# Transformer layer with RWKV mixing, differential attention and gated feed-forward

A Trainium2 kernel in Tile, and a series of changes to it. Each change is traced through the code, then its result is given.

The kernel runs one layer over T = 640 columns, 512 prompt tokens and eight streams of 16 tokens, with features on the 128 partitions. The mixing stage is written as Python generators, such as `rwkv`, `attention`, `attn_prompt` and `ada`, which `Interleave` steps by estimated engine times, so that TensorE, VectorE, ScalarE and GpSimd work of several tasks is interleaved. Tasks ask for PSUM banks with `yield 1` or a larger count, and hand over to one another through conditions on `fl`; semaphores for tile accesses are generated automatically. Large matrix products split fp32 operands into two fp16 parts and accumulate three products in PSUM. After the output projection, the feed-forward works through eight sections of pairs, forms seven half-size products for most blocks, and adds the down-projection into `f`.

## The inputs

The reference program's inputs, by name, type and shape:

~~~text
x_prompt: float32 [1, 512, 2048]
x_sample: float32 [8, 16, 2048]
c_prompt: float32 [1, 2048]
c_sample: float32 [8, 2048]
cache_k: float32 [1, 8, 512, 8, 128]
cache_v: float32 [1, 8, 512, 8, 128]
state_wkv: float32 [1, 8, 16, 64, 64]
state_shift: float32 [1, 8, 3328]
state_ffn_conv: float32 [1, 8, 2, 11264]
w_ada: float32 [1, 2048, 12288]
b_ada: float32 [1, 12288]
g_pre_mix: float32 [1, 2048]
g_post_mix: float32 [1, 2048]
g_pre_ffn: float32 [1, 2048]
g_post_ffn: float32 [1, 2048]
w_in: float32 [1, 2048, 6400]
lam_q1: float32 [1, 64]
lam_k1: float32 [1, 64]
lam_q2: float32 [1, 64]
lam_k2: float32 [1, 64]
g_subln: float32 [1, 128]
mu_shift: float32 [1, 3328]
w0: float32 [1, 1024]
w_w2: float32 [1, 64, 1024]
a0: float32 [1, 1024]
w_a2: float32 [1, 64, 1024]
w_g2: float32 [1, 128, 1024]
k_k: float32 [1, 1024]
k_a: float32 [1, 1024]
r_k: float32 [1, 16, 64]
ln_x_w: float32 [1, 1024]
ln_x_b: float32 [1, 1024]
w_out: float32 [1, 2048, 2048]
w_up: float32 [1, 2048, 11264]
w_conv_ffn: float32 [1, 3, 11264]
w_down: float32 [1, 5632, 2048]
~~~

## The kernel

This version passes the check below. Parts that the changes do not touch are left out, as marked.

~~~python
import math
from contextlib import ExitStack
import concourse.bass as bass
import concourse.tile as tile
from concourse import mybir
from concourse._compat import with_exitstack
F32 = mybir.dt.float32
F16 = mybir.dt.float16
I32 = mybir.dt.int32
AF = mybir.ActivationFunctionType
ALU = mybir.AluOpType
AX = mybir.AxisListType
P = 128
D = 2048
KD = 16
TP = 512
NS = 8
TS = 16
T = TP + NS * TS
HN = ((0, 384), (384, 640))
HF = ((320, 640), (0, 320))
HL = ((256, 640), (0, 256))
DFF = 5632
NPAIR = DFF // P
SECS = (6, 6, 6, 6, 6, 4, 4, 6)
HT = T // 2
NPE = 3
NP0 = 1
WS = 2
WO = 2
WH = 4
YI = 5
RING = 4
NE = 2
EPS = 1e-6
GN_EPS = 64e-5
SW = 64.0
SH = 16.0
INV = 1.0 / (SW * SH)
XG = 2
NKW = 10
PF = ((), (1, 3, 5), (1, 3, 5))
PQ = ((3, 6), (), range(8), range(8), range(0, 8, 2))
PA = (0, 2, 4, 6)
YP = (range(0, KD, 2), (0, 2, 5, 7, 10, 12, 15))
W0 = (16.0, 20.0)
IW = (3.5, 4.0, 3.5, 3.5)
TCX = dict(schedule_with_timeline_sim=True)
LAM_INIT = 0.8 - 0.6 * math.exp(-0.3 * 0)
C_DEC = math.exp(-0.5)
V_BADA = 0
V_GPM = 96
V_GPO = 112
V_GPF = 128
V_GPOF = 144
V_MU = 160
V_W0 = 186
V_A0 = 194
V_KK = 202
V_KA = 210
V_RK = 218
V_LNW = 226
V_LNB = 234
V_GSUB = 242
NV = V_GSUB + 1
C_BONE = 0
C_MP = 128
C_MS = 192
C_SM = 256
C_NEG = 258
C_LM = 514
C_E16 = 516
NC = 532
C_ST = NC
C_DP = 0
C_DS = 64
C_SEL = 144
NST = 153
C_ID = NC + NST
# ... lines 80 to 109 left out
class Interleave:
    SLACK = (0.4, 0.4, 0.4, 0.4)
    class Task:
        def __init__(self, gen, prio, t):
            self.gen, self.prio, self.t, self.want, self.held, self.send = gen, prio, t, None, [], None
    def __init__(self):
# ... lines 116 to 122 left out
        self.busy_pump = False
    def start(self, banks):
        self.on = True
        self.free_at = {b: 0.0 for b in banks}
        self.pinned = set()
    def off(self):
        self.on = False
    def pe(self, cost):
        self.clk += cost
        if self.cur:
            self.cur.t = self.clk + 0.2
    def op(self, e, cost):
# ... lines 135 to 143 left out
        if self.cur:
            self.cur.t = s + cost + 0.12
    def wait(self, us):
        if self.cur:
            self.cur.t = max(self.cur.t, self.clk) + us
    def spawn(self, gen, prio, t=None):
        if t is None:
            t = self.cur.t if self.cur else self.clk
        self.tasks.append(self.Task(gen, prio, t))
        self.tasks.sort(key=lambda z: z.prio)
    def take(self):
        b = min((b for b in self.free_at if b not in self.pinned), key=lambda b: self.free_at[b])
        self.pinned.add(b)
        return b
    def unpin(self, b):
        self.pinned.discard(b)
        self.free_at[b] = self.cur.t if self.cur else self.clk
# ... lines 161 to 202 left out
    def step(self):
        assert self.tasks
        self.pump()
        self.clk += 0.1
    def drain(self, cond):
        while not cond():
            self.step()
@with_exitstack
def layer_kernel(ctx: ExitStack, tc: tile.TileContext, xT, cT, vecs, consts, lamv, wada1, wada2,
# ... lines 212 to 215 left out
    def nm(s):
        uid[0] += 1
        return f"{s}_{uid[0]}"
    S = Interleave()
    MUL, ADD, SUB = ALU.mult, ALU.add, ALU.subtract
    def free(o):
        n = 1
        for d in o.shape[1:]:
            n *= d
        return n
    def mm(out, lhsT, rhs, start, stop):
        nc.tensor.matmul(out, lhsT, rhs, start=start, stop=stop, skip_group_check=True)
        n = free(out)
        if rhs.dtype == F16:
            S.pe(n / 2400 + 0.002)
        else:
            m = out.shape[0]
            S.pe(max(64, n) * 4 / 2400 / (4 if m <= 32 else 2 if m <= 64 else 1) + 0.005)
    def tpe(out, in_):
        nc.tensor.transpose(out, in_, ident)
        S.pe(0.08)
    def act(out, in_, func, scale=1.0, bias=0.0, accum=None):
        if accum is None:
            nc.scalar.activation(out, in_, func, scale=scale, bias=bias)
        else:
            nc.scalar.activation(out, in_, func, scale=scale, bias=bias, accum_out=accum)
        S.op("A", free(out) * 0.838e-3 + 0.09)
        if S.cur:
            S.cur.t += 0.13
    def tt(out, a, b, op):
        nc.vector.tensor_tensor(out, a, b, op)
        S.op("V", free(out) * 1.04e-3 + 0.07)
    def pt(out, a, b, op):
        nc.gpsimd.tensor_tensor(out, a, b, op)
        S.op("P", free(out) * 2.16e-3 + 0.13)
    def ts(out, a, s1, s2=None, op0=ALU.mult, op1=None):
        if op1 is None:
            nc.vector.tensor_scalar(out, a, s1, None, op0)
        else:
            nc.vector.tensor_scalar(out, a, s1, s2, op0, op1)
        S.op("V", free(out) * 0.55e-3 + 0.07)
    def stt(out, a, s, b, op0, op1):
        nc.vector.scalar_tensor_tensor(out, a, s, b, op0, op1)
        S.op("V", free(out) * 1.04e-3 + 0.07)
    def cpy(out, a, psum=False):
        nc.vector.tensor_copy(out, a)
        S.op("V", free(out) * (1.04e-3 if psum else 0.55e-3) + 0.07)
    def rec(out, a):
        nc.vector.reciprocal(out, a)
        S.op("V", free(out) * 6.5e-3 + 0.07)
    def rmax(out, a):
        nc.vector.reduce_max(out, a, axis=AX.X)
        S.op("V", free(a) * 1.04e-3 + 0.07)
    def rsum(out, a):
        nc.vector.reduce_sum(out, a, axis=AX.X)
        S.op("V", free(a) * 1.04e-3 + 0.07)
    def tp(out, a):
        nc.vector.transpose(out=out, in_=a)
        S.op("V", free(out) * 1.04e-3 + 0.07)
    cp = ctx.enter_context(tc.tile_pool(name="cp", bufs=1))
    dr = ctx.enter_context(tc.tile_pool(name="dr", bufs=1, space=bass.MemoryType.DRAM))
    pp = ctx.enter_context(tc.tile_pool(name="pp", bufs=1, space=bass.MemoryType.PSUM))
    wp = ctx.enter_context(tc.tile_pool(name="wp", bufs=1))
    ap_ = ctx.enter_context(tc.tile_pool(name="ap", bufs=1))
    def bank(i):
        return pp.tile([P, 512], F32, tag=f"b{i}", name=nm("ps"))
    S.mk = bank
    class Rot:
        def __init__(self, ids):
            self.ids, self.i = ids, 0
        def __call__(self):
            b = bank(self.ids[self.i % len(self.ids)])
            self.i += 1
            return b
    ident = cp.tile([P, P], F32, name="ident")
    ones = cp.tile([P, 1], F32, name="ones")
    ggm = cp.tile([P, KD, 9], F32, name="ggm")
    gsf = cp.tile([P, KD, 9], F32, name="gsf")
    shf = cp.tile([P, KD, 9], F32, name="shf")
    ggf = cp.tile([P, KD, 9], F32, name="ggf")
    mxd = [dr.tile([P, 2, T], F16, name=f"mxd{i}") for i in range(KD)]
    x1d = dr.tile([P, KD, T], F32, name="x1d")
    def split(hl, st, n, sw=SW):
        act(hl[:, 0, :n], st[:, :n], AF.Copy, scale=sw)
        stt(hl[:, 1, :n], st[:, :n], sw, hl[:, 0, :n], MUL, SUB)
    wpools, whpools = [(wp, "ws", WS)], [(wp, WH)]
    def wtile():
        uid[1] += 1
        pool, tag, bufs = wpools[uid[1] % len(wpools)]
        return pool.tile([P, 1024], F32, tag=tag, bufs=bufs, name=nm("ws"))
    def whtile():
        uid[2] += 1
        pool, bufs = whpools[uid[2] % len(whpools)]
        return pool.tile([P, 2, 1024], F16, tag="wh", bufs=bufs, name=nm("wh"))
    def unit(src, n):
        st = wtile()
        nc.sync.dma_start(st[:, :n], src)
        hl = whtile()
        split(hl, st, n)
        return hl
    def gstep(ps, it, rhs, n0, n1, first, last):
        hl, kk, k = it
        n = n1 - n0
# ... lines 319 to 321 left out
        mm(ps[:, :n], wh_, rl, False, False)
        mm(ps[:, :n], wl_, rh, False, last)
    def gemm(ps, order, rhs, n0, n1):
        for i, it in enumerate(order):
            gstep(ps, it, rhs, n0, n1, i == 0, i == len(order) - 1)
            S.pump()
    def rsqrt(out, src, pool, tag):
        shp = list(src.shape)
        y = pool.tile(shp, F32, tag=tag + "y", name=nm("rsy"))
        t = pool.tile(shp, F32, tag=tag + "t", name=nm("rst"))
        hx = pool.tile(shp, F32, tag=tag + "h", name=nm("rsh"))
# ... lines 333 to 339 left out
    def split_act(hl, src, n0, n1):
        act(hl[:, 0, n0:n1], src, AF.Copy)
        tt(hl[:, 1, n0:n1], src, hl[:, 0, n0:n1], SUB)
    def sv(ap2):
        return ap2.rearrange("p (s t) -> p s t", t=TS)
    def sb(v):
        return v.unsqueeze(2).broadcast_to([P, NS, TS])
    hT = ap_.tile([P, KD, 2, T], F16, tag="A", name="hT")
    def rh_h(k, part, n0, n1):
        return hT[:, k, part, n0:n1]
    START = (49, 48, 24, 32, 40)
    mix_pool = ctx.enter_context(ExitStack())
    mc = mix_pool.enter_context(tc.tile_pool(name="mc", bufs=1))
    cst = mc.tile([P, NC], F32, name="cst")
    vec = mc.tile([P, NV], F32, name="vec")
    cta = mc.tile([P, KD, 32], F32, name="cta")
    ssh = mc.tile([P, 26, NS], F32, name="ssh")
    sho = mc.tile([P, 26, 9], F32, name="sho")
    w0h = mc.tile([P, 8], F32, name="w0h")
    a0h = mc.tile([P, 8], F32, name="a0h")
    nkk_v = mc.tile([P, 8], F32, name="nkk_v")
    ka2 = mc.tile([P, 8], F32, name="ka2")
    kb2 = mc.tile([P, 8], F32, name="kb2")
    gsub = mc.tile([P, 1], F32, name="gsub")
    lam = mc.tile([P, 1], F32, name="lam")
    nlam = mc.tile([P, 1], F32, name="nlam")
    dsl = mc.tile([P, 80], F32, name="dsl")
    lpa = mix_pool.enter_context(tc.tile_pool(name="lpa", bufs=1))
    def ext_tile():
        return lpa.tile([P, 1 + TP + NS * (TS + 1)], F32, tag="ext", bufs=3, name=nm("ext"))
    def ext_s(e):
        return e[:, 1 + TP:].rearrange("p (s t) -> p s t", t=TS + 1)
    def ext_mix(pool, e, idx, tag, x=None):
        es = ext_s(e)
        if x is None:
            x = pool.tile([P, T], F32, tag=tag, name=nm(tag))
# ... lines 376 to 392 left out
    with ExitStack() as sx:
        sp = sx.enter_context(tc.tile_pool(name="sp", bufs=1))
        cin = sp.tile([P, KD, 9], F32, name="cin")
        cs0 = sp.tile([P, NST], F32, name="cs0")
        gsm = sp.tile([P, KD, 9], F32, name="gsm")
        shm = sp.tile([P, KD, 9], F32, name="shm")
        lam_in = sp.tile([P, 4, 64], F32, name="lam_in")
        xg = [sp.tile([P, XG, T], F32, name=f"x_{j}") for j in range(KD // XG)]
# ... lines 401 to 412 left out
        cth = sp.tile([P, KD, 9], F32, name="cth")
# ... lines 414 to 416 left out
        acc = sp.tile([P, T], F32, name="sqs")
        for j in range(KD):
            sq = acc if j == 0 else sp.tile([P, T], F32, tag="sq", bufs=3, name=nm("sq"))
# ... lines 420 to 425 left out
        ms = sp.tile([P, 5], F32, name="ms")
        rs = sp.tile([P, 5], F32, name="rs")
        ts(ms, stb[:, 0:5], 1.0 / D, EPS, MUL, ADD)
        rsqrt(rs, ms, sp, "rq")
        rb = sp.tile([P, T], F32, name="rb")
# ... lines 431 to 435 left out
        b1 = sp.tile([P, KD], F32, name="b1")
        g16 = sp.tile([P, KD], F32, name="g16")
# ... lines 438 to 446 left out
        def modulation(j):
            ab = abs_[:, 256 * (j % 2):256 * (j % 2) + 256]
            for a in range(4):
                w = sp.tile([P, 1024], F32, tag="wa", bufs=8, name=nm("wa"))
# ... lines 451 to 454 left out
            asb = sp.tile([P, 256], F32, tag="asb", bufs=2, name=nm("asb"))
# ... lines 456 to 461 left out
        def modulated(j):
            xn = sp.tile([P, T], F32, tag="xn", bufs=2, name=nm("xn"))
            tt(xn, xs[j], rb, MUL)
            hf = sp.tile([P, T], F32, tag="hf", bufs=2, name=nm("hf"))
# ... lines 466 to 469 left out
        def units_of(u):
            for cis in (START[0:2], START[2:4], START[4:5]):
# ... lines 472 to 474 left out
                hl = whtile() if n == 1024 else sp.tile([P, 2, 512], F16, tag="wq", bufs=2, name=nm("wq"))
# ... lines 476 to 506 left out
        lpr = sp.tile([P, 2, 64], F32, name="lpr")
        lsm = sp.tile([P, 2], F32, name="lsm")
        tt(lpr, lam_in[:, 0:4:2, :], lam_in[:, 1:4:2, :], MUL)
        nc.vector.reduce_sum(lsm, lpr, axis=AX.X)
        act(lsm, lsm, AF.Exp)
        stt(lam, lsm[:, 0:1], LAM_INIT, lsm[:, 1:2], ADD, SUB)
        lco = sp.tile([P, 2], F32, name="lco")
        lam1 = sp.tile([P, 1], F32, name="lam1")
        ts(lam1, lam, -1.0, -1.0, MUL, ADD)
        stt(lco[:, 1:2], cst[:, C_LM + 1:C_LM + 2], lam1, ones[:, 0:1], MUL, ADD)
        ts(nlam, lam, -1.0)
        ts(dsl, cs0[:, C_DS:C_DS + 80], lco[:, 1:2])
        sg = lpa.tile([P, 2, T], F16, name="SG")
        tw = lpa.tile([P, 2, T], F16, name="TW")
        def parts_of(hl, x):
            act(hl[:, 0], x, AF.Copy, scale=SH)
            stt(hl[:, 1], x, SH, hl[:, 0], MUL, SUB)
        for ci in START:
# ... lines 525 to 533 left out
            elif ci == 48:
                x = ext_mix(sp, e, ci - 24, "x48")
                act(x[0:64, :], x[0:64, :], AF.Tanh)
                hl = sp.tile([P, 2, T], F16, name="twhl")
# ... lines 538 to 543 left out
    lp = mix_pool.enter_context(tc.tile_pool(name="lp", bufs=1, reuse_waits="tile"))
# ... lines 545 to 566 left out
    HS = (slice(0, 64), slice(64, 128))
    QH = tuple(slice(32 * q, 32 * q + 32) for q in range(4))
    HB = (slice(0, 32), slice(64, 96))
    HK = (slice(32, 64), slice(96, 128))
    HB16 = (slice(0, 16), slice(64, 80))
    NB = 10
    wrow = lp.tile([P, 20], F32, name="wrow")
    nc.vector.memset(wrow, 1.0)
    zer = lp.tile([P, T], F32, tag="pts", name="zer")
    nc.vector.memset(zer, 0.0)
    tds = [dr.tile([2 * NB, 32, 2, 32], F32, name=f"td{i}") for i in range(3)]
# ... lines 578 to 582 left out
    def on_halves(pst, fn):
        for (n0, n1), ps in zip(HN, pst):
            fn(ps[:, :n1 - n0], n0, n1)
    mt_, direct = [], set()
    def mixed(k, n0, n1, src, tile_):
        if mt_:
            direct.add((k, n0))
            split_act(mt_[0][:, k], src, n0, n1)
        else:
            hl = tile_().rearrange("p (u t) -> p u t", u=2)
            split_act(hl, src, 0, n1 - n0)
            nc.gpsimd.dma_start(mxd[k][:, :, n0:n1], hl)
    class Seg:
        def __init__(self):
            self.AR = lp.tile([P, NB, 64], F32, tag="AR", bufs=3, name=nm("AR"))
            self.GB = lp.tile([P, NB, 128], F32, tag="GB", bufs=3, name=nm("GB"))
            self.VT = lp.tile([P, NB, 64], F32, tag="VT", bufs=3, name=nm("VT"))
    def rwkv(c, er, ek, ev):
        if c:
            yield lambda: ("rest", c - 1, 1) in fl
        bk = lp.tile([P, 20, 2, 32], F32, tag="bk", name=nm("bk"))
# ... lines 604 to 611 left out
        lw = lp.tile([P, 3, P], F32, tag="t2", name=nm("lw"))
        nc.sync.dma_start(lw, lora[c])
        L0 = lp.tile([P, T], F32, tag="L0", name=nm("L0"))
        L1 = lp.tile([P, T], F32, tag="L1", name=nm("L1"))
        th = bk[:, :, 0, :]
        nk = lp.tile([P, T], F32, tag="nk", name=nm("nk"))
        t2 = lp.tile([P, T], F32, tag="t2", name=nm("t2"))
        dcol = lp.tile([P, 24], F32, tag="dcol", bufs=2, name=nm("dcol"))
        bo = lp.tile([P, T], F32, tag="bo", bufs=2, name=nm("bo"))
        S.wait(3.0 if c else W0[1])
        wl = lp.tile([P, 3, P], F16, tag="lora", name=nm("lora"))
        wg = lp.tile([P, 2, P], F16, tag="lorg", bufs=2, name=nm("lorg"))
# ... lines 624 to 628 left out
        def lora_mm(ps, z, n0, n1):
            mm(ps, wl[:, z], tw[:, z, n0:n1], True, False)
            mm(ps, wl[HS[z], 2], tw[HS[z], z, n0:n1], False, True)
# ... lines 632 to 653 left out
        sq = lp.tile([P, T], F32, tag="t2", name=nm("sq"))
# ... lines 655 to 659 left out
        nrm = lp.tile([P, 5, 2], F32, tag="nrm", name=nm("nrm"))
# ... lines 661 to 678 left out
        for s in range(2):
# ... lines 680 to 683 left out
            AR, GB, VT = sg_.AR, sg_.GB, sg_.VT
# ... lines 685 to 695 left out
            BT = bk[:, NB * s:NB * s + NB]
            tt(BT, BT, v32(Rc[:, tk]).unsqueeze(2).broadcast_to([P, NB, 2, 32]), MUL)
            BT = BT.rearrange("p b u t -> p b (u t)")
# ... lines 699 to 707 left out
            gd = dr.tile([2 * NB, 32, 32], F32, tag="gd", bufs=3, name=nm("gd"))
# ... lines 709 to 740 left out
    def inverse(c, s, gd):
        GB, VT = segs[c, s].GB, segs[c, s].VT
        td = tds[(2 * c + s) % 3]
        S.wait(IW[0])
        yield 0
        if c or s:
            yield lambda: ("inv", 2 * c + s - 1) in fl
        AU = lp.tile([4 * NB, 16, 16], F32, tag="AU", name=nm("AU"))
        TU = lp.tile([4 * NB, 2, 16, 16], F32, tag="TU", name=nm("TU"))
# ... lines 750 to 752 left out
        X = TU[:, 0]
        tuf = TU.rearrange("p u t j -> p (u t j)")
        nc.gpsimd.memset(tuf, 0.0)
        nc.gpsimd.memset(tuf[:, 0:256:17], 1.0)
        S.wait(IW[1])
        yield 0
        for k in range(15):
            n, m = 15 - k, k + 1
            tm = lp.tile([4 * NB, 64], F32, tag="fs", name=nm("fs"))
# ... lines 762 to 772 left out
        fl.add(("inv", 2 * c + s))
        S.wait(IW[2])
        yield 0
        for h in range(2):
            nc.sync.dma_start(VT[HB[h]], td[NB * h:NB * h + NB].rearrange("b t u j -> t b (u j)"))
        S.wait(IW[3])
        yield 0
        ps, = yield 1
        UT = lp.tile([P, NB, 16], F32, tag="UT", name=nm("UT"))
# ... lines 782 to 803 left out
    def first(sg_, i, pc, rhs_s, rhs_v, start):
        for h in range(2):
            mm(pc[HS[h]], sg_.AR[HS[h], i, :], rhs_s(h), start, False)
        for h in range(2):
            mm(pc[HB[h]], sg_.GB[HK[h], i, 0:32], rhs_v(h), False, True)
    def streams(c, dcol):
        sn = lp.tile([P, NS, 64], F32, tag="sn", name=nm("sn"))
# ... lines 811 to 813 left out
        GB, VT = sg_.GB, sg_.VT
        XV = lp.tile([P, 4, 2, 64], F32, tag="t3", name=nm("XVs"))
# ... lines 816 to 822 left out
        for h in range(2):
            nc.gpsimd.tensor_tensor(XV[HK[h]], vrep[HK[h]], m4[HK[h]], MUL)
            tt(XV[HB[h]], pc[HB[h]], m4[HB[h]], MUL)
        S.wait(1.0)
        yield 0
        for q in range(4):
# ... lines 829 to 836 left out
        tm = lp.tile([P, 4, 64], F32, tag="ytm", name=nm("ytm"))
# ... lines 838 to 844 left out
    def chain(c, wg, dcol, bo):
# ... lines 846 to 848 left out
        St = lp.tile([P, 64], F32, tag="S", bufs=3, name=nm("S"))
        nc.gpsimd.memset(St, 0.0)
        yield lambda: ("seg", c, 0) in fl
        for b in range(16):
# ... lines 853 to 862 left out
            GB, VT = sg_.GB, sg_.VT
# ... lines 864 to 873 left out
            S2 = lp.tile([P, 64], F32, tag="S", bufs=3, name=nm("S"))
# ... lines 875 to 880 left out
            if b % 8 == 7:
                if b == 7:
                    if c:
                        yield lambda: ("gn", c - 1) in fl
                    ytks[c] = ytk = lp.tile([P, 10, 64], F32, tag="ytk", name=nm("ytk"))
# ... lines 886 to 903 left out
        sq = lp.tile([P, T], F32, tag="t3", name=nm("sqy")).rearrange("p (b v) -> p b v", v=64)
        vs = lp.tile([P, 10], F32, tag="vs", name=nm("vs"))
        vr = lp.tile([P, 10], F32, tag="vr", name=nm("vr"))
# ... lines 907 to 916 left out
        ys = lp.tile([P, T], F32, tag="ys", name=nm("ys"))
# ... lines 918 to 925 left out
        def gate_mm(ps, n0, n1):
            mm(ps, wg[:, 0], sg[:, 0, n0:n1], True, False)
            mm(ps, wg[:, 0], sg[:, 1, n0:n1], False, False)
            mm(ps, wg[:, 1], sg[:, 0, n0:n1], False, True)
# ... lines 930 to 932 left out
        mixed(8 + c, 0, T, ys, lambda: lp.tile([P, T], F32, tag="t3", name=nm("hl")).bitcast(F16))
        fl.add(("out", c))
    qbd = [lp.tile([P, NS, 32], F32, name=f"qbd{i}") for i in range(2)]
    for z in qbd:
        nc.vector.memset(z, 0.0)
    def softmax(s_ps, n, pt, D_out, dmask, extra):
        mx = lp.tile([P, 2], F32, tag="mx", bufs=3, name=nm("mx"))
        sm = lp.tile([P, 2], F32, tag="sm", bufs=3, name=nm("sm"))
        rmax(mx[:, 0:1], s_ps)
        if extra is not None:
            rmax(mx[:, 1:2], extra)
            tt(mx[:, 0:1], mx[:, 0:1], mx[:, 1:2], ALU.max)
        ts(mx[:, 0:1], mx[:, 0:1], -0.125)
        act(pt[:, 0:n], s_ps, AF.Exp, scale=0.125, bias=mx[:, 0:1], accum=sm[:, 0:1])
        if extra is not None:
            act(pt[:, n:n + P], extra, AF.Exp, scale=0.125, bias=mx[:, 0:1], accum=sm[:, 1:2])
            tt(sm[:, 0:1], sm[:, 0:1], sm[:, 1:2], ADD)
        rec(sm[:, 0:1], sm[:, 0:1])
        ts(D_out, dmask, sm[:, 0:1])
        S.wait(1.1)
    def sub_norm(osb, n, tag):
        ssq = lp.tile([P, n], F32, tag="ssq" + tag, name=nm("ssq"))
        rr = lp.tile([P, n], F32, tag="rr" + tag, name=nm("rr"))
        for i in range(n):
            jk = lp.tile([P, P], F32, tag="jk", name=nm("jk"))
            act(jk, osb[:, i, :], AF.Square, accum=ssq[:, i:i + 1])
        ts(ssq, ssq, 1.0 / P, EPS, MUL, ADD)
        rsqrt(rr, ssq, lp, "aq" + tag)
        dgs = []
        for i in range(n):
            dg = lp.tile([P, P], F32, tag="dga" + tag, bufs=2, name=nm("dga"))
            ts(dg, ident, rr[:, i:i + 1])
            dgs.append(dg)
        S.wait(0.7)
        return dgs
    ring_src = [src for h in range(8) for g in range(2)
                for src in [ckT[h, 4 * g + i] for i in range(4)] + [cvN[h, g, k] for k in range(4)]]
    ring = []
    def ring_fill(n):
        if n < len(ring_src):
            z = lp.tile([P, 512], F32, tag="ckv", bufs=RING, name=nm("ckv"))
# ... lines 974 to 978 left out
    def attn_streams(h, qb, kT, vtk):
        osb = lp.tile([P, 2, P], F32, tag="osbs", name=nm("osbs"))
        for g in range(2):
            n0 = 16 * h + 8 * g
            spi, = yield ("pin", 1)
            sps = bank(spi)
            for i in range(4):
                while S.cur.t < ring[n0 + i][1]:
                    S.cur.t = ring[n0 + i][1]
                    yield 0
                mm(sps[32 * i:32 * i + 32, :], qb[:, 4 * g + i, :], ring[n0 + i][0], True, True)
                ring_fill(n0 + i + RING)
            sp2, = yield 1
            for i in range(4):
                mm(sp2[32 * i:32 * i + 32, 0:P], qb[:, 4 * g + i, :], kT[:, TP:T], True, True)
            nw = lp.tile([P, P], F32, tag="nw", name=nm("nw"))
            tt(nw, sp2[:, 0:P], cst[:, C_NEG + g * P:C_NEG + (g + 1) * P], ADD)
            pt = lp.tile([P, T], F32, tag="pts", name=nm("pts"))
            Dm = lp.tile([P, 80], F32, tag="Dms", name=nm("Dms"))
            softmax(sps, 512, pt, Dm, dsl, nw)
            S.unpin(spi)
            aps, = yield 1
            for k in range(5):
                mm(aps[:, k * 80:k * 80 + 80], pt[:, k * P:(k + 1) * P], Dm, True, True)
            aT = lp.tile([P, 5, 80], F32, tag="aTs", name=nm("aTs"))
            act(aT, aps[:, 0:400].rearrange("p (k q) -> p k q", q=80), AF.Copy)
            opi, = yield ("pin", 1)
            ops = bank(opi)
            for k in range(4):
                while S.cur.t < ring[n0 + 4 + k][1]:
                    S.cur.t = ring[n0 + 4 + k][1]
                    yield 0
                cvt = ring[n0 + 4 + k][0].rearrange("p (i d) -> p i d", d=P)
                for i in range(4):
                    mm(ops[32 * i:32 * i + 32, 0:P], aT[:, k, 16 * i:16 * i + 32], cvt[:, i, :], k == 0, False)
                ring_fill(n0 + 4 + k + RING)
            for i in range(4):
                mm(ops[32 * i:32 * i + 32, 0:P], aT[:, 4, 16 * i:16 * i + 32], vtk[:, 4, :], False, True)
            act(osb[:, g, :], ops[:, 0:P], AF.Copy)
            S.unpin(opi)
        dgs = sub_norm(osb, 2, "s")
        tp, = yield 1
        for i in range(2):
            mm(tp[:, i * P:(i + 1) * P], osb[:, i, :], dgs[i], True, True)
        om = lp.tile([P, NS * TS], F32, tag="oms", name=nm("oms"))
        act(sv(om), tp[:, 0:256].rearrange("p (s t) -> p s t", t=32)[:, :, 0:16], AF.Copy, scale=gsub[:, 0:1])
        mixed(h, TP, T, om, lambda: lp.tile([P, 2 * NS * TS], F16, tag="hls", name=nm("hls")))
        fl.add(("as", h))
    neg = lp.tile([P, 64], F32, name="neg")
    nc.vector.memset(neg, -1e30)
    def attn_prompt(h, osb, qT, kT, vtk):
        NQ = TP // P
        def scores(j, banks):
            n = P * (j + 1)
            s = [b[:, 0:n] for b in banks]
            for u in range(2):
                for m in range(2):
                    r = u ^ m
                    o, n1 = P * j + 64 * r, n - 64 * (1 - r)
                    mm(s[m][HS[r], 0:n1], qT[HS[m], o:o + 64], kT[HS[m], 0:n1], True, True)
                    if r == 0:
                        mm(s[m][HS[0], n1:n], ident[HS[m], HS[m]], neg[HS[m], :], True, True)
            return s
        def soft(j, s):
            n = P * (j + 1)
            mx = lp.tile([P, 2], F32, tag="mx", bufs=3, name=nm("mx"))
            sm = lp.tile([P, 2], F32, tag="sm", bufs=3, name=nm("sm"))
            rr = lp.tile([P, 3], F32, tag="rsp", bufs=2, name=nm("rsp"))
            pts = []
            for m in range(2):
                rmax(mx[:, m:m + 1], s[m])
                ts(mx[:, m:m + 1], mx[:, m:m + 1], -0.125)
                pt = lp.tile([P, 512], F32, tag=f"ptp{m}", name=nm("ptp"))
                act(pt[:, 0:n], s[m], AF.Exp, scale=0.125, bias=mx[:, m:m + 1], accum=sm[:, m:m + 1])
                pts.append(pt[:, 0:n])
            rec(rr[:, 0:2], sm)
            stt(rr[:, 2:3], sm[:, 0:1], nlam, rr[:, 1:2], MUL, MUL)
            stt(pts[0], pts[1], rr[:, 2:3], pts[0], MUL, ADD)
            S.wait(1.1)
            return pts[0], rr
        def values(j, ops, aT, rr):
            for k in range(j + 1):
                mm(ops, aT[:, k, :], vtk[:, k, :], k == 0, k == j)
            act(osb[:, j, :], ops, AF.Copy, scale=rr[:, 0:1])
        s = scores(0, (yield 2))
        last = None
        for j in range(NQ):
            pt, rr = soft(j, s)
            b, *sb_ = yield 3 if j + 1 < NQ else 2
            if last is not None:
                values(j - 1, b[:, 384:512] if j + 1 < NQ else sb_[0][:, 0:P], *last)
            for k in range(j + 1):
                tpe(b[:, k * P:(k + 1) * P], pt[:, k * P:(k + 1) * P])
            aT = lp.tile([P, NQ, P], F32, tag="aTp", name=nm("aTp"))
            act(aT[:, 0:j + 1, :], b[:, 0:(j + 1) * P].rearrange("p (k q) -> p k q", q=P), AF.Copy)
            last = aT, rr
            if j + 1 < NQ:
                s = scores(j + 1, sb_)
        ops, = yield 1
        values(NQ - 1, ops[:, 0:P], *last)
        fl.add(("apq", h))
    def attn_prompt_end(h, osb):
        yield lambda: ("apq", h) in fl
        om = ext_tile() if h == ALT else lp.tile([P, T], F32, tag="vT", name=nm("om"))
        for i0 in (0, 2):
            dgs = sub_norm(osb[:, i0:i0 + 2, :], 2, "p")
            tp, = yield 1
            for i in range(2):
                mm(tp[:, i * P:(i + 1) * P], osb[:, i0 + i, :], dgs[i], True, True)
            act(om[:, i0 * P:(i0 + 2) * P], tp[:, 0:256], AF.Copy, scale=gsub[:, 0:1])
        mixed(h, 0, TP, om[:, 0:TP], lambda: lp.tile([P, TP], F32, tag="ptp0", name=nm("hlp")).bitcast(F16))
        fl.add(("ap", h))
    attended = lambda h: ("as", h) in fl and ("ap", h) in fl
    ALT = 6
    def attention(h, qb, qT, kT, vT):
        if h:
            yield lambda: attended(h - 1)
        vtk = lp.tile([P, 5, P], F32, tag="vtk", name=nm("vtk"))
        for i0, i1 in ((0, 4), (4, 5)):
            ps, = yield 1
            for i in range(i0, i1):
                tpe(ps[:, (i - i0) * P:(i - i0 + 1) * P], vT[:, i * P:(i + 1) * P])
            act(vtk[:, i0:i1, :], ps[:, 0:(i1 - i0) * P].rearrange("p (i d) -> p i d", d=P), AF.Copy)
        osb = lp.tile([P, 4, P], F32, tag="osbp", name=nm("osbp"))
        S.spawn(attn_prompt(h, osb, qT, kT, vtk), 2)
        S.spawn(attn_prompt_end(h, osb), 2)
        S.spawn(attn_streams(h, qb, kT, vtk), 2)
        yield 0
    def attn_in(h):
        qb = qbd[h == ALT]
        if h == ALT:
            vT, kT, qT = (ext_tile()[:, 0:n] for n in (T, T, TP))
        else:
            qT = lp.tile([P, TP], F32, tag="qT", name=nm("qT"))
            kT = lp.tile([P, T], F32, tag="kT", name=nm("kT"))
            vT = lp.tile([P, T], F32, tag="vT", name=nm("vT"))
        def ev_q(hf, n0, n1, ps):
            if hf == 0:
                act(qT[:, 0:384], ps[:, 0:384], AF.Copy, scale=INV)
            else:
                act(qT[:, 384:512], ps[:, 0:128], AF.Copy, scale=INV)
                for m in range(2):
                    act(qb[HS[m], :, 16 * m:16 * m + 16], sv(ps[HS[m], 128:256]), AF.Copy, scale=INV)
        def ev_to(dst):
            def f(hf, n0, n1, ps):
                act(dst[:, n0:n1], ps[:, :n1 - n0], AF.Copy, scale=INV)
            return f
# ... lines 1126 to 1132 left out
    def ada():
        S.wait(W0[0])
        yield 0
        for i, out, g_off, kind in comps:
            acc = lp.tile([P, 512], F32, tag="acc", name=nm("acc"))
            for k in range(KD):
                ws = []
                for u in range(2):
                    w = lp.tile([P, 1024], F32, tag="wa", bufs=2, name=nm("wa"))
                    nc.sync.dma_start(w, wada2[i, k, u])
                    ws.append(w)
                S.wait(6.0)
                ab, = yield 1
                for u in range(2):
# ... lines 1147 to 1149 left out
                if k == 0:
                    cpy(acc, ab, psum=True)
                else:
                    tt(acc, acc, ab, ADD)
                S.wait(3.0)
                yield 0
            tp, = yield 1
            for s in range(4):
                tpe(tp[:, s * P:(s + 1) * P], acc[:, s * P:(s + 1) * P])
            src = tp.rearrange("p (s g i) -> p g s i", s=4, g=4)[:, :, :, 0:9]
            bb = vec[:, V_BADA + 16 * (i + 2):V_BADA + 16 * (i + 3)].rearrange("p (g s) -> p g s", s=4)
            tt(out.rearrange("p (g s) i -> p g s i", s=4), src, bb.unsqueeze(3).broadcast_to([P, 4, 4, 9]), ADD)
# ... lines 1162 to 1167 left out
        fl.add("ada")
    S.spawn(ada(), 3)
    S.spawn(rwkv(0, first_ext[24], first_ext[32], first_ext[40]), 0)
    nr, na = 1, 0
    while nr < 8 or na < 8:
        can_r = nr < 8 and ("ext", nr - 1) in fl
        can_a = na < min(8, nr) and (
            na == 0 or (("ext", 7) in fl if na == ALT else attended(na - 1 - (na == ALT + 1))))
        if can_r and (nr <= na + 1 or nr == na + 2 and not can_a):
            es3 = [rw_in(24 + nr), rw_in(32 + nr), rw_in(40 + nr)]
            S.spawn(rwkv(nr, *es3), 0)
# ... lines 1179 to 1185 left out
    mt = ap_.tile([P, KD, 2, T], F16, tag="A", name="mt")
    mt_.append(mt)
    there = [k for k in range(KD) if ("out", k - 8) in fl or ("as", k) in fl and ("ap", k) in fl]
    KORD = there + [k for k in range(KD) if k not in there]
    NT = len(there)
    def rh_m(k, part, n0, n1):
        return mt[:, k, part, n0:n1]
    def out_units(j):
        us = [unit(woutT[j, :, u * 1024:(u + 1) * 1024], 1024) for u in range(2)]
        return [(us[k // 8], k % 8, k) for k in KORD]
# ... lines 1196 to 1218 left out
    hp = ctx.enter_context(tc.tile_pool(name="hp", bufs=1, reuse_waits="tile"))
    FB = hp.tile([P, 7, 8, 2, HT], F16, tag="B", name="FB")
    op_pool = ctx.enter_context(ExitStack())
    op = op_pool.enter_context(tc.tile_pool(name="op", bufs=1, reuse_waits="tile"))
    mo = op.tile([P, KD, T], F32, name="mo")
    wpools += [(op, "ws", WO)] * (WO // 2)
    class SumSq:
        def __init__(self, pool, tags=(("qa", 4), ("sq", 2), ("rbt", 2)), n=HT):
            self.pool, self.acc, self.tags, self.ps, self.n, self.nb = pool, None, tags, None, n, n // 64
        def tile(self, i):
            tag, bufs = self.tags[i]
            return self.pool.tile([P, self.n], F32, tag=tag, bufs=bufs, name=nm("sq"))
        def add(self, src):
            first = self.acc is None
            sq = self.tile(0 if first else 1)
            act(sq, src, AF.Square)
            if first:
                self.acc = sq
            else:
                nc.gpsimd.tensor_tensor(self.acc, self.acc, sq, ADD)
        def sum(self, ps, more=()):
            self.ps = ps
            z = [self.acc, *more]
            for n, sq in enumerate(z):
                for i in range(self.nb):
                    mm(ps[0:64, i:i + 1], sq[:, 64 * i:64 * i + 64], ones[:, 0:1], n == i == 0, n == len(z) - 1)
        def rstd(self, ps=None):
            if self.ps is None:
                self.sum(ps)
            rs = self.pool.tile([64, self.nb], F32, tag="rs", bufs=2, name=nm("rs"))
            ms = self.pool.tile([64, self.nb], F32, tag="ms", bufs=2, name=nm("ms"))
# ... lines 1250 to 1252 left out
        def rows(self, ps, rs):
            for i in range(self.nb):
                mm(ps[:, 64 * i:64 * i + 64], rs[:, i:i + 1].broadcast_to([64, P]), ident[0:64, 0:64], True, True)
            rb = self.tile(2)
# ... lines 1257 to 1264 left out
    def split_neg(hi, lo, src):
        act(hi, src, AF.Copy, scale=-1.0)
        stt(lo, src, -1.0, hi, MUL, SUB)
# ... lines 1268 to 1275 left out
    def post_mix(hf, sums):
        n0, n1 = HF[hf]
        xts = []
        def xload(j):
            xts.append(op.tile([P, HT], F32, tag="xt", bufs=8, name=nm("xt")))
            nc.sync.dma_start(xts[-1], xT[:, j, n0:n1])
        for j in range(6):
            xload(j)
        S.wait(2.0)
        yield 0
        ps, = yield 1
# ... lines 1287 to 1291 left out
        for j in range(KD):
# ... lines 1293 to 1302 left out
            if j % 2:
                yield 0
        S.wait(0.0 if hf else 2.0)
        yield 0
        ps, = yield 1
# ... lines 1308 to 1312 left out
            def on(i, k):
                return pt if k in PQ[i] else tt
            def h2(i, k, m, j):
                on(i, k)(m, m, rb, MUL)
                act(m, m, AF.Identity, scale=gsf[:, j, 0:1], bias=shf[:, j, 0:1])
# ... lines 1318 to 1373 left out
    def parts(k):
        (a0, a1), (b0, b1) = HF
        return mo[:, k, a0:a1], mo[:, k, b0:b1], mo[:, 8 + k, b0:b1]
    sums = [SumSq(op) for _ in HF]
    def out_done(j, hf, ps):
        n0, n1 = HF[hf]
        act(mo[:, j, n0:n1], ps[:, :HT], AF.Copy, scale=INV)
        sums[hf].add(mo[:, j, n0:n1])
# ... lines 1382 to 1391 left out
    for hf, (n0, n1) in enumerate(HF):
# ... lines 1393 to 1400 left out
        S.spawn(post_mix(hf, sums[hf]), 1, S.eng["A"])
    def product(ps, hl, i, first, last):
        for k in range(8):
            gstep(ps, (hl, k, k), lambda k, part, n0, n1: FB[:, i, k, part, :], 0, HT, first and k == 0, last and k == 7)
            S.pump()
    def wload(ci, u):
        st = wtile()
        nc.sync.dma_start(st, wupT[ci, :, u * 1024:(u + 1) * 1024])
        return st
    def wsplit(st, sw=SW):
        hl = whtile()
        split(hl, st, 1024, sw)
        return hl
    ea = ap_.tile([P, NPE + NP0, 4, HT], F32, tag="A", name="ea")
# ... lines 1415 to 1419 left out
    def ahead_unit():
        ci, u, sw = loads.pop(0)
        hls.append(wsplit(wload(ci, u), sw))
    def next_unit():
        if loads:
            ahead_unit()
        return hls.pop(0)
# ... lines 1427 to 1452 left out
    fp = ctx.enter_context(tc.tile_pool(name="fp", bufs=1, reuse_waits="tile"))
    whpools[:] = [(wp, WH)] * WH + [(fp, 5 - WH)] * (5 - WH)
    cwv = fp.tile([P, 264], F32, name="cwv")
    nc.sync.dma_start(cwv, cwT)
    EW = 2 + TP + NS * (TS + 2)
    ZW = EW - 2
    fb = Rot(range(8))
    PS = TP - HT
# ... lines 1461 to 1463 left out
    def stage(t, n):
        pool, tag, bufs = wtags[t]
        return pool.tile([P, 1024], F32, tag=tag, bufs=bufs, name=nm("ws"))[:, 0:n]
    def wstage(t, src):
        st = stage(t, src.shape[1])
        nc.sync.dma_start(st, src)
        return st
    def half(t):
        return fp.tile([P, HT], F32, tag=t, bufs=2 if t == "p0" else 1, name=nm(t))
    class Weights:
        def __init__(self, w11, w12, w21, w22, s):
            self.w11, self.w12, self.w21, self.w22, self.s = w11, w12, w21, w22, s
            self.n = w11.shape[1]
# ... lines 1477 to 1504 left out
    OUP = ((2, 3), (0, 0), (1, 4), (0, 1), (1, 5), (2, 2), (1, 6))
    ODN = ((2, 3), (0, 0), (1, 4), (0, 1), (3, 5), (3, 2), (2, 6))
    def up_pair(m, e1, e2):
        def to_first(fn, e):
            fn(e[:, 2 + HT:2 + TP], slice(0, PS), lambda z: z)
            fn(e[:, 2 + TP:].rearrange("p (s t) -> p s t", t=TS + 2)[:, :, 2:TS + 2], slice(PS, HT), sv)
# ... lines 1511 to 1539 left out
    def down_weights(j, m0, n):
        h = n // 2 * P
        st1 = wstage(("w11", "w12")[j % 2], wdnT[j, :, m0 * P:(m0 + n) * P])
        st2 = wstage("w22", wdnT[8 + j, :, m0 * P:(m0 + n) * P])
        return Weights(st1[:, 0:h], st1[:, h:], st2[:, 0:h], st2[:, h:], stage("s" if j % 2 else "w21", h))
    def down_pair(j, w, forms, first, last, prep):
        prods = seven(w, lambda i, k, part: forms[k][:, i, part, :], ODN)
        (a0, a1), (b0, b1) = HF
        f11, f21, f12, f22 = f[:, j, a0:a1], f[:, 8 + j, a0:a1], f[:, j, b0:b1], f[:, 8 + j, b0:b1]
        def add(o, first=False, by=INV):
            if first:
                act(o, next(prods)[:, :HT], AF.Copy, scale=by)
            else:
                stt(o, next(prods)[:, :HT], by, o, MUL, ADD)
# ... lines 1554 to 1565 left out
        def first_parts(z):
            zs = z[:, TP + 2:TP + 2 + NS * (TS + 2)].rearrange("p (s t) -> p s t", t=TS + 2)[:, :, 0:TS]
            return (z[:, HT:TP], slice(0, PS), lambda o: o), (zs, slice(PS, HT), sv)
        def whole(i, x):
            act(fm[:, i, 0], x, AF.Copy)
            tt(fm[:, i, 1], x, fm[:, i, 0], SUB)
        def pieces(i, z):
            for x, r, v in first_parts(z):
                act(v(fm[:, i, 0, r]), x, AF.Copy)
                tt(v(fm[:, i, 1, r]), x, v(fm[:, i, 0, r]), SUB)
# ... lines 1576 to 1593 left out
    def section(si):
        m0, n = sum(SECS[:si]), SECS[si]
        hist = fp.tile([P, 2, 6, 2 * NS], F32, tag="hist", bufs=1, name=nm("hist"))
        last2 = fp.tile([P, 2, 6, 2 * (NS + 1)], F32, tag="last2", bufs=1, name=nm("last2"))
        for gv in range(2):
            nc.sync.dma_start(hist[:, gv, 0:n, :], chist[:, 44 * gv + m0:44 * gv + m0 + n, :])
        return m0, n, hist, last2
    def gated(sec, m):
        m0, n, hist, last2 = sec
        es2 = []
        for gv in range(2):
            e = fp.tile([P, EW], F32, tag="fe", bufs=3, name=nm("fe"))
            nc.gpsimd.memset(e[:, 0:2], 0.0)
            es = e[:, 2 + TP:].rearrange("p (s t) -> p s t", t=TS + 2)
            nc.gpsimd.tensor_copy(es[:, :, 0:2], hist[:, gv, m, :].rearrange("p (s t) -> p s t", t=2))
            es2.append(e)
        up_pair(m0 + m, *es2)
        z = []
        for gv, e in enumerate(es2):
            ci = 44 * gv + m0 + m
            es = e[:, 2 + TP:].rearrange("p (s t) -> p s t", t=TS + 2)
            nc.gpsimd.tensor_copy(last2[:, gv, m, 0:2], e[:, TP:TP + 2])
            nc.gpsimd.tensor_copy(last2[:, gv, m, 2:].rearrange("p (s t) -> p s t", t=2), es[:, :, TS:TS + 2])
            zt = fp.tile([P, EW], F32, tag="z", bufs=3, name=nm("z"))
# ... lines 1618 to 1626 left out
        if m == n - 1:
            for gv in range(2):
                nc.gpsimd.dma_start(cvo[:, 44 * gv + m0:44 * gv + m0 + n, :], last2[:, gv, 0:n, :])
        return z
    f = ahead = None
    sec = section(0)
    for si, npair in enumerate(SECS):
        acts = []
        m0 = sec[0]
        for i in range(npair):
            m = i if si == len(SECS) - 1 else i // 2 + i % 2 * (npair // 2)
            z = ahead or gated(sec, m)
            ahead = None
            if si == len(SECS) - 1:
                zz = z[0][:, TP + 2:].rearrange("p (s t) -> p s t", t=TS + 2)[:, :, 0:TS]
                if m % 2 == 0:
                    ah2 = fp.tile([P, 2, 2, T], F16, tag="act", bufs=3, name=nm("act"))
                ah = ah2[:, m % 2]
                split_act(ah, z[0][:, 0:TP], 0, TP)
                act(sv(ah[:, 0, TP:T]), zz, AF.Copy)
                tt(sv(ah[:, 1, TP:T]), zz, sv(ah[:, 0, TP:T]), SUB)
                acts.append(ah)
                continue
            if i % 2 == 0:
                fm = fp.tile([P, 7, 2, HT], F16, tag="act", bufs=3, name=nm("act"))
                acts.append(fm)
                zk = z[0]
            forms_of(fm, i % 2, zk, z[0], z[1][:, 0:HT])
        if si < len(SECS) - 1:
            sec = section(si + 1)
            ahead = gated(sec, 0)
# ... lines 1658 to 1672 left out
        if f is None:
            f = ap_.tile([P, KD, T], F32, tag="A", name="f")
        if si < len(SECS) - 1:
            ws = [down_weights(j, m0, npair) for j in range(2)]
            def prep(j):
                if j + 2 < KD // 2:
                    ws.append(down_weights(j + 2, m0, npair))
            for j in range(KD // 2):
                down_pair(j, ws[j], acts, si == 0, si == len(SECS) - 2, lambda: prep(j))
        else:
            x1t = hp.tile([P, KD * T + NKW * npair * P], F32, tag="B", name="x1")
# ... lines 1684 to 1693 left out
            for h, (n0, n1) in enumerate(HL):
                sq = SumSq(fp, (("fe", 3), ("z", 3), ("rbt", 1)), n1 - n0)
                for j in range(KD):
# ... lines 1697 to 1703 left out
                    else:
                        last = fp.tile([P, n1 - n0], F32, tag="p0", bufs=2, name=nm("sql"))
# ... lines 1706 to 1754 left out
_OUTS = [("yT", (P, KD, T)), ("kTo", (8, P, T)), ("vTo", (8, P, T)), ("wkvp", (8, P, 64)),
# ... lines 1756 to 1772 left out
def kernel(**inputs):
# ... lines 1774 to 1781 left out
    for name, a in lay.items():
        arrays[f"in_{name}"] = a
        args.append(nc.dram_tensor(f"in_{name}", a.shape, _mybir.dt.from_np(a.dtype), kind="ExternalInput").ap())
    for name, shape in _OUTS:
        args.append(nc.dram_tensor(f"out_{name}", shape, _mybir.dt.float32, kind="ExternalOutput").ap())
# ... lines 1787 to 1791 left out
~~~

## The check

Each version is built for the chip and then run in the instruction-level simulator with its race detector on. The run must end, and the outputs must be finite and agree with the reference within bounds. A version can fail by a data race (a PSUM bank conflict among them), a semaphore race, a deadlock, NaN or inf, wrong values, a read of memory that it has not written, or a refusal by the build. The simulator fills memory that was never written with NaN and refuses most reads of bytes that still belong to an earlier tile. Tile gives a tile its slot at its first write; tiles of one tag take their slots in the order in which the code first writes them, while other ready work may be reordered; a deadlock over slots is found when the kernel is built.

## Change 1, to the kernel above

This one passes the check and is taken as given; some later changes start from it.

~~~diff
--- before.py
+++ after.py
@@ -231,9 +231,6 @@
         else:
             m = out.shape[0]
             S.pe(max(64, n) * 4 / 2400 / (4 if m <= 32 else 2 if m <= 64 else 1) + 0.005)
-    def tpe(out, in_):
-        nc.tensor.transpose(out, in_, ident)
-        S.pe(0.08)
     def act(out, in_, func, scale=1.0, bias=0.0, accum=None):
         if accum is None:
             nc.scalar.activation(out, in_, func, scale=scale, bias=bias)
@@ -1068,7 +1065,7 @@
             if last is not None:
                 values(j - 1, b[:, 384:512] if j + 1 < NQ else sb_[0][:, 0:P], *last)
             for k in range(j + 1):
-                tpe(b[:, k * P:(k + 1) * P], pt[:, k * P:(k + 1) * P])
+                mm(b[:, k * P:(k + 1) * P], pt[:, k * P:(k + 1) * P], ident, True, True)
             aT = lp.tile([P, NQ, P], F32, tag="aTp", name=nm("aTp"))
             act(aT[:, 0:j + 1, :], b[:, 0:(j + 1) * P].rearrange("p (k q) -> p k q", q=P), AF.Copy)
             last = aT, rr
@@ -1097,7 +1094,7 @@
         for i0, i1 in ((0, 4), (4, 5)):
             ps, = yield 1
             for i in range(i0, i1):
-                tpe(ps[:, (i - i0) * P:(i - i0 + 1) * P], vT[:, i * P:(i + 1) * P])
+                mm(ps[:, (i - i0) * P:(i - i0 + 1) * P], vT[:, i * P:(i + 1) * P], ident, True, True)
             act(vtk[:, i0:i1, :], ps[:, 0:(i1 - i0) * P].rearrange("p (i d) -> p i d", d=P), AF.Copy)
         osb = lp.tile([P, 4, P], F32, tag="osbp", name=nm("osbp"))
         S.spawn(attn_prompt(h, osb, qT, kT, vtk), 2)
@@ -1155,7 +1152,7 @@
                 yield 0
             tp, = yield 1
             for s in range(4):
-                tpe(tp[:, s * P:(s + 1) * P], acc[:, s * P:(s + 1) * P])
+                mm(tp[:, s * P:(s + 1) * P], acc[:, s * P:(s + 1) * P], ident, True, True)
             src = tp.rearrange("p (s g i) -> p g s i", s=4, g=4)[:, :, :, 0:9]
             bb = vec[:, V_BADA + 16 * (i + 2):V_BADA + 16 * (i + 3)].rearrange("p (g s) -> p g s", s=4)
             tt(out.rearrange("p (g s) i -> p g s i", s=4), src, bb.unsqueeze(3).broadcast_to([P, 4, 4, 9]), ADD)
~~~

## Change 2, on top of change 1

This one passes the check and is taken as given; a later change starts from it.

~~~diff
--- before.py
+++ after.py
@@ -359,7 +359,7 @@
     kb2 = mc.tile([P, 8], F32, name="kb2")
     gsub = mc.tile([P, 1], F32, name="gsub")
     lam = mc.tile([P, 1], F32, name="lam")
-    nlam = mc.tile([P, 1], F32, name="nlam")
+    dpl = mc.tile([P, 64], F32, name="dpl")
     dsl = mc.tile([P, 80], F32, name="dsl")
     lpa = mix_pool.enter_context(tc.tile_pool(name="lpa", bufs=1))
     def ext_tile():
@@ -510,8 +510,9 @@
         lco = sp.tile([P, 2], F32, name="lco")
         lam1 = sp.tile([P, 1], F32, name="lam1")
         ts(lam1, lam, -1.0, -1.0, MUL, ADD)
-        stt(lco[:, 1:2], cst[:, C_LM + 1:C_LM + 2], lam1, ones[:, 0:1], MUL, ADD)
-        ts(nlam, lam, -1.0)
+        for j in range(2):
+            stt(lco[:, j:j + 1], cst[:, C_LM + j:C_LM + j + 1], lam1, ones[:, 0:1], MUL, ADD)
+        ts(dpl, cs0[:, C_DP:C_DP + 64], lco[:, 0:1])
         ts(dsl, cs0[:, C_DS:C_DS + 80], lco[:, 1:2])
         sg = lpa.tile([P, 2, T], F16, name="SG")
         tw = lpa.tile([P, 2, T], F16, name="TW")
@@ -1021,61 +1022,35 @@
         act(sv(om), tp[:, 0:256].rearrange("p (s t) -> p s t", t=32)[:, :, 0:16], AF.Copy, scale=gsub[:, 0:1])
         mixed(h, TP, T, om, lambda: lp.tile([P, 2 * NS * TS], F16, tag="hls", name=nm("hls")))
         fl.add(("as", h))
-    neg = lp.tile([P, 64], F32, name="neg")
-    nc.vector.memset(neg, -1e30)
-    def attn_prompt(h, osb, qT, kT, vtk):
-        NQ = TP // P
-        def scores(j, banks):
-            n = P * (j + 1)
-            s = [b[:, 0:n] for b in banks]
-            for u in range(2):
-                for m in range(2):
-                    r = u ^ m
-                    o, n1 = P * j + 64 * r, n - 64 * (1 - r)
-                    mm(s[m][HS[r], 0:n1], qT[HS[m], o:o + 64], kT[HS[m], 0:n1], True, True)
-                    if r == 0:
-                        mm(s[m][HS[0], n1:n], ident[HS[m], HS[m]], neg[HS[m], :], True, True)
-            return s
-        def soft(j, s):
-            n = P * (j + 1)
-            mx = lp.tile([P, 2], F32, tag="mx", bufs=3, name=nm("mx"))
-            sm = lp.tile([P, 2], F32, tag="sm", bufs=3, name=nm("sm"))
-            rr = lp.tile([P, 3], F32, tag="rsp", bufs=2, name=nm("rsp"))
-            pts = []
+    def attn_prompt(h, g, osb, qT, kT, vtk):
+        for q in range(g, 8, 2):
+            n = 64 * (q + 1)
+            sps, = yield 1
             for m in range(2):
-                rmax(mx[:, m:m + 1], s[m])
-                ts(mx[:, m:m + 1], mx[:, m:m + 1], -0.125)
-                pt = lp.tile([P, 512], F32, tag=f"ptp{m}", name=nm("ptp"))
-                act(pt[:, 0:n], s[m], AF.Exp, scale=0.125, bias=mx[:, m:m + 1], accum=sm[:, m:m + 1])
-                pts.append(pt[:, 0:n])
-            rec(rr[:, 0:2], sm)
-            stt(rr[:, 2:3], sm[:, 0:1], nlam, rr[:, 1:2], MUL, MUL)
-            stt(pts[0], pts[1], rr[:, 2:3], pts[0], MUL, ADD)
-            S.wait(1.1)
-            return pts[0], rr
-        def values(j, ops, aT, rr):
-            for k in range(j + 1):
-                mm(ops, aT[:, k, :], vtk[:, k, :], k == 0, k == j)
-            act(osb[:, j, :], ops, AF.Copy, scale=rr[:, 0:1])
-        s = scores(0, (yield 2))
-        last = None
-        for j in range(NQ):
-            pt, rr = soft(j, s)
-            b, *sb_ = yield 3 if j + 1 < NQ else 2
-            if last is not None:
-                values(j - 1, b[:, 384:512] if j + 1 < NQ else sb_[0][:, 0:P], *last)
-            for k in range(j + 1):
-                mm(b[:, k * P:(k + 1) * P], pt[:, k * P:(k + 1) * P], ident, True, True)
-            aT = lp.tile([P, NQ, P], F32, tag="aTp", name=nm("aTp"))
-            act(aT[:, 0:j + 1, :], b[:, 0:(j + 1) * P].rearrange("p (k q) -> p k q", q=P), AF.Copy)
-            last = aT, rr
-            if j + 1 < NQ:
-                s = scores(j + 1, sb_)
-        ops, = yield 1
-        values(NQ - 1, ops[:, 0:P], *last)
-        fl.add(("apq", h))
+                mm(sps[HS[m], 0:n], qT[HS[m], 64 * q:64 * q + 64], kT[HS[m], 0:n], True, True)
+            pt = lp.tile([P, 512], F32, tag=f"ptp{g}", name=nm("ptp"))
+            Dm = lp.tile([P, 64], F32, tag=f"Dmp{g}", name=nm("Dmp"))
+            softmax(sps[:, 0:n], n, pt, Dm, dpl, None)
+            aps, = yield 1
+            nkt = (n + 127) // P
+            for k in range(nkt):
+                kw = min(P, n - k * P)
+                mm(aps[0:kw, k * 64:k * 64 + 64], pt[:, k * P:k * P + kw], Dm, True, True)
+            aT = lp.tile([P, 4, 64], F32, tag=f"aTp{g}", name=nm("aTp"))
+            full = n // P
+            if full:
+                cpy(aT[:, 0:full, :], aps[:, 0:full * 64].rearrange("p (k q) -> p k q", q=64), psum=True)
+            if full < nkt:
+                cpy(aT[0:64, full, :], aps[0:64, full * 64:full * 64 + 64], psum=True)
+            r = HS[q % 2]
+            ops, = yield 1
+            for k in range(nkt):
+                kw = min(P, n - k * P)
+                mm(ops[r, 0:P], aT[0:kw, k, :], vtk[0:kw, k, :], k == 0, k == nkt - 1)
+            act(osb[r, q // 2, :], ops[r, 0:P], AF.Copy)
+        fl.add(("apq", h, g))
     def attn_prompt_end(h, osb):
-        yield lambda: ("apq", h) in fl
+        yield lambda: ("apq", h, 0) in fl and ("apq", h, 1) in fl
         om = ext_tile() if h == ALT else lp.tile([P, T], F32, tag="vT", name=nm("om"))
         for i0 in (0, 2):
             dgs = sub_norm(osb[:, i0:i0 + 2, :], 2, "p")
@@ -1097,7 +1072,8 @@
                 mm(ps[:, (i - i0) * P:(i - i0 + 1) * P], vT[:, i * P:(i + 1) * P], ident, True, True)
             act(vtk[:, i0:i1, :], ps[:, 0:(i1 - i0) * P].rearrange("p (i d) -> p i d", d=P), AF.Copy)
         osb = lp.tile([P, 4, P], F32, tag="osbp", name=nm("osbp"))
-        S.spawn(attn_prompt(h, osb, qT, kT, vtk), 2)
+        for g in range(2):
+            S.spawn(attn_prompt(h, g, osb, qT, kT, vtk), 2)
         S.spawn(attn_prompt_end(h, osb), 2)
         S.spawn(attn_streams(h, qb, kT, vtk), 2)
         yield 0
~~~

## Change 3, on top of change 2

~~~diff
--- before.py
+++ after.py
@@ -1566,8 +1566,8 @@
         whole(6, fd)
     def section(si):
         m0, n = sum(SECS[:si]), SECS[si]
-        hist = fp.tile([P, 2, 6, 2 * NS], F32, tag="hist", bufs=1, name=nm("hist"))
-        last2 = fp.tile([P, 2, 6, 2 * (NS + 1)], F32, tag="last2", bufs=1, name=nm("last2"))
+        hist = fp.tile([P, 2, SECS[-1], 2 * NS], F32, tag="hist", bufs=1, name=nm("hist"))
+        last2 = fp.tile([P, 2, SECS[-1], 2 * (NS + 1)], F32, tag="last2", bufs=1, name=nm("last2"))
         for gv in range(2):
             nc.sync.dma_start(hist[:, gv, 0:n, :], chist[:, 44 * gv + m0:44 * gv + m0 + n, :])
         return m0, n, hist, last2
@@ -1612,9 +1612,9 @@
             ahead = None
             if si == len(SECS) - 1:
                 zz = z[0][:, TP + 2:].rearrange("p (s t) -> p s t", t=TS + 2)[:, :, 0:TS]
-                if m % 2 == 0:
-                    ah2 = fp.tile([P, 2, 2, T], F16, tag="act", bufs=3, name=nm("act"))
-                ah = ah2[:, m % 2]
+                if m % 3 == 0:
+                    ah3 = fp.tile([P, 3, 2, T], F16, tag="act", bufs=3, name=nm("act"))
+                ah = ah3[:, m % 3]
                 split_act(ah, z[0][:, 0:TP], 0, TP)
                 act(sv(ah[:, 0, TP:T]), zz, AF.Copy)
                 tt(sv(ah[:, 1, TP:T]), zz, sv(ah[:, 0, TP:T]), SUB)
~~~

The change sizes `hist` and `last2` by `SECS[-1]` and packs the last section's activations three to an `act` tile instead of two. Two things are to be checked: whether the `ah3` tiles fit the `act` slots and obtain them without a cycle of waits, and whether `SECS[-1]` is at least the pair count of every section that indexes `hist` and `last2`.

An `ah3` tile is `[P, 3, 2, T]` in `F16`: 3 × 2 × 640 × 2 = 7,680 bytes per partition. The tag `act` also serves `fm`, `[P, 7, 2, HT]`, with 7 × 2 × 320 × 2 = 8,960 bytes, and a slot has the size of its largest tile, so `ah3` fits. In the last section `m = i` runs from 0 to 5, and `m % 3 == 0` holds at 0 and 3: two tiles for `bufs=3`.

The `fm` tiles of each earlier section are read in its `down_pair` loop, which stands before the next section's first `act` write. For its slot the first `ah3` therefore waits only for accesses issued earlier, and the second needs no release of the first, so no circle of waits arises. Each `ah` is still a `[P, 2, T]` slice; `split_act` fills columns 0 to 511 and the two `sv` writes fill 512 to 639.

`SECS` is `(6, 6, 6, 6, 6, 4, 4, 6)`, so `SECS[-1]` is 6, its maximum. `hist[:, gv, 0:n, :]` and index `m`, at most 5, stay inside, and both tiles keep their shape.

Verdict: it passes the check.

Result: the version passed the check.

## Change 4, on top of change 1

~~~diff
--- before.py
+++ after.py
@@ -1027,7 +1027,7 @@
         NQ = TP // P
         def scores(j, banks):
             n = P * (j + 1)
-            s = [b[:, 0:n] for b in banks]
+            s = [banks[0][:, 0:n], banks[-1][:, 512 - n:512]]
             for u in range(2):
                 for m in range(2):
                     r = u ^ m
@@ -1057,7 +1057,7 @@
             for k in range(j + 1):
                 mm(ops, aT[:, k, :], vtk[:, k, :], k == 0, k == j)
             act(osb[:, j, :], ops, AF.Copy, scale=rr[:, 0:1])
-        s = scores(0, (yield 2))
+        s = scores(0, (yield 1))
         last = None
         for j in range(NQ):
             pt, rr = soft(j, s)
~~~

The change right-aligns the second map's scores in their bank and requests one bank instead of two for the first `scores` call. Two things are to be checked: whether the `mm` writes of the two maps, from different row halves of `qT` and `kT`, may share one bank and its partitions, and whether `s[0]` and `s[1]` occupy disjoint columns that stay intact until `soft` reads them.

The call `s = scores(0, (yield 1))` passes one bank, so `banks[0]` and `banks[-1]` are the same bank, with `n` = 128. At `u` = 0, `m` = 1, `r = u ^ m` is 1: the stationary operand `qT[HS[m], o:o + 64]` lies on partitions 64–127 and the output on partitions 64–127. The next `mm` is `u` = 1, `m` = 0, again `r` = 1: the stationary operand lies on partitions 0–63, the output again on 64–127. No wait stands between the two.

Both use 64 × 64 tiles, from row tiles 64 and 0. The Trainium skill's page "TensorE: Matmul & The Clock Gate" has matmuls of distinct row groups run concurrently, starting about 4 ns apart, so issue order does not separate them. The Trainium skill's page "PSUM — Partial Sum Buffer" states that writes from different row tiles of one mode into one bank and quadrant collide.

The columns are disjoint: `s[0]` has 0:128 and `s[1]` has 384:512. The collision goes by bank and quadrant, so this separation does not help, and the two score products race before `soft` reads them.

Verdict: it fails with a data race.

Result: the version failed with a data race.

~~~text
PsumBankConflict: PSUM bank conflict (core 0): PE WRITE(ps_235_1979) and the earlier PE WRITE(ps_235_1979) both use PSUM bank 4, partitions 64-95, and nothing orders them: the earlier instruction is PE instruction #1930 and engine PE is only synchronized with PE instructions through #1832. PSUM collision: two Tensor Engine matmuls from different row tiles (stationary operands at SBUF partitions 64 and 0, tiling mode 64x64) write the same PSUM bank quadrant (partitions 64-127 and 64-127) without ordering. The PE array runs different row tiles of one tiling mode concurrently; on trn2 this is NRT error 1004 (PSUM_COLLISION) at 4 or more fp32 columns per matmul and silently wrong sums at 1-2 columns. Order the two with a semaphore wait, or put them on different banks. (neuron-cc's scheduler fences such pairs, in a pass concourse does not run; Tile serializes the accesses to each PSUM bank.)
[cut]
~~~

## Change 5, on top of change 1

~~~diff
--- before.py
+++ after.py
@@ -1027,7 +1027,7 @@
         NQ = TP // P
         def scores(j, banks):
             n = P * (j + 1)
-            s = [b[:, 0:n] for b in banks]
+            s = [banks[0][:, 0:n], banks[-1][:, 512 - n:512]]
             for u in range(2):
                 for m in range(2):
                     r = u ^ m
~~~

The change places the second map's scores in the last columns of the last bank given to `scores`, instead of the first columns. Two things are to be checked: whether every column of `s[1]` that `soft` reads is written by the score or `neg` products at its new offset, and whether `banks` is an indexable sequence whose first and last entries are the two intended banks at each call.

The second view is `banks[-1][:, 512 - n:512]`, n columns wide, with n = 128, 256, 384 and 512 and starts 384, 256, 128 and 0. All writes go through this view. For `m` = 1, `u` = 0 gives `r` = 1 and `mm` fills partitions 64–127, columns `0:n` of the view. `u` = 1 gives `r` = 0 and fills partitions 0–63 up to `n1` = n − 64, and the `neg` product fills `n1:n`. Every row and column is written, and `rmax` and `act` in `soft` read the same view, while `pt[:, 0:n]` is not shifted.

The first call receives the two banks of `(yield 2)`, and entries 0 and -1 of two are the first and the second. Later calls receive `sb_`, which the star in `b, *sb_ = yield 3` makes a list of two, with `b` apart from both.

The maps so stay in separate banks. All products of `m` = 0 use `HS[0]` rows and write the first bank; all of `m` = 1, its `neg` product included, use `HS[1]` rows and write the last. Within one `scores` call no bank receives writes from two row tiles.

Verdict: it passes the check.

Result: the version passed the check.

## Change 6, on top of change 5

~~~diff
--- before.py
+++ after.py
@@ -1061,9 +1061,9 @@
         last = None
         for j in range(NQ):
             pt, rr = soft(j, s)
-            b, *sb_ = yield 3 if j + 1 < NQ else 2
+            b, *sb_ = yield (2, 3, 3, 2)[j]
             if last is not None:
-                values(j - 1, b[:, 384:512] if j + 1 < NQ else sb_[0][:, 0:P], *last)
+                values(j - 1, b[:, 384:512] if j < 3 else sb_[0][:, 0:P], *last)
             for k in range(j + 1):
                 mm(b[:, k * P:(k + 1) * P], pt[:, k * P:(k + 1) * P], ident, True, True)
             aT = lp.tile([P, NQ, P], F32, tag="aTp", name=nm("aTp"))
~~~

The change requests two banks instead of three at the first query tile, so that the second `scores` call puts both maps in one bank. Two things are to be checked: whether `mm` writes from different row halves of `qT` and `kT` may go to the same bank and partitions, and whether the bank counts leave `b`, `sb_` and the `values` output in distinct, sufficient space for every `j`.

At `j` = 0, `(2, 3, 3, 2)[j]` is 2, so `b, *sb_` leaves one bank in `sb_`. The following `scores(j + 1, sb_)` has `banks[0]` and `banks[-1]` equal and n = 256. At `u` = 0, `m` = 1, `r` is 1 and `o` is 128 + 64 = 192: `qT[HS[1], 192:256]` is stationary on partitions 64–127, and the product writes partitions 64–127, columns 256:512. The next `mm`, `u` = 1, `m` = 0, also has `r` = 1: `qT[HS[0], 192:256]` on partitions 0–63 writes partitions 64–127, columns 0:256.

These are row tiles 64 and 0 of the 64 × 64 mode, on one bank and the same quadrants, with no wait between them. The Trainium skill's page "PSUM — Partial Sum Buffer" counts such a pair as a collision, whichever columns are touched, and leaves the ordering to software. The second pass of `scores` is a data race.

The space itself suffices. `values` writes `b[:, 384:512]` at `j` = 1 and 2, beside at most 384 transposed columns, and uses `sb_[0]` at `j` = 3, where four transposes fill `b`.

Verdict: it fails with a data race.

Result: the version failed with a data race.

~~~text
PsumBankConflict: PSUM bank conflict (core 0): PE WRITE(ps_257_2069) and the earlier PE WRITE(ps_257_2069) both use PSUM bank 1, partitions 64-95, and nothing orders them: the earlier instruction is PE instruction #1993 and engine PE is only synchronized with PE instructions through #1937. PSUM collision: two Tensor Engine matmuls from different row tiles (stationary operands at SBUF partitions 64 and 0, tiling mode 64x64) write the same PSUM bank quadrant (partitions 64-127 and 64-127) without ordering. The PE array runs different row tiles of one tiling mode concurrently; on trn2 this is NRT error 1004 (PSUM_COLLISION) at 4 or more fp32 columns per matmul and silently wrong sums at 1-2 columns. Order the two with a semaphore wait, or put them on different banks. (neuron-cc's scheduler fences such pairs, in a pass concourse does not run; Tile serializes the accesses to each PSUM bank.)
[cut]
~~~
